# A change to a kernel

A Trainium2 kernel in raw Bass. Each change is traced through the code before it is run; then its result is given, and at the end why.

## The inputs

From the reference program:

~~~python
D_MODEL = 1024
BATCH = 1
SEQ = 256
DEPTH = 2
CHUNK = 64
N_META = 16
BLOCK = 128
N_MIXERS = 3
HEAD_DIM = 64
N_HEADS = D_MODEL // HEAD_DIM
N_KV_HEADS = 4
KV_GROUP = N_HEADS // N_KV_HEADS
KV_DIM = N_KV_HEADS * HEAD_DIM
WINDOW = 128
WINDOW_CHUNKS = WINDOW // CHUNK
ROPE_THETA = 10000.0
D_LRU = D_MODEL
LRU_BLOCK = 256
N_LRU_BLOCKS = D_LRU // LRU_BLOCK
CONV_WIDTH = 4
LRU_C = 8.0
D_FF = 2816
RMS_EPS = 1e-6
N_SB = len(range(0, DEPTH, N_MIXERS))
N_SWA = len(range(1, DEPTH, N_MIXERS))
N_LRU = len(range(2, DEPTH, N_MIXERS))
kernel_name = "hybrid_chunk_causal_sb_swa_rglru_macaron"
_drawn_inputs = setup_inputs
def setup_inputs(seed: int = 0) -> dict:
    key = jax.random.key(seed)
    ks = jax.random.split(key, 20)
    def nrm(k, shape, fan_in):
        return jax.random.normal(k, shape, jnp.float32) * fan_in ** -0.5
    u = jax.random.uniform(ks[18], (N_LRU, D_LRU), jnp.float32, minval=0.9, maxval=0.999)
    a_base = u ** (1.0 / LRU_C)
    lru_lambda = jnp.log(a_base) - jnp.log1p(-a_base)
    return {
        "x": jax.random.normal(ks[0], (BATCH, SEQ, D_MODEL), jnp.float32),
        "meta_tokens": jax.random.normal(ks[1], (N_META, D_MODEL), jnp.float32),
        "norm_g": 1.0 + 0.05 * jax.random.normal(ks[2], (DEPTH, 6, D_MODEL), jnp.float32),
        "ffn_w_gate": nrm(ks[3], (DEPTH, 2, D_MODEL, D_FF), D_MODEL),
        "ffn_w_up": nrm(ks[4], (DEPTH, 2, D_MODEL, D_FF), D_MODEL),
        "ffn_w_down": nrm(ks[5], (DEPTH, 2, D_FF, D_MODEL), D_FF),
        "sb_w_in": nrm(ks[6], (N_SB, D_MODEL, 3 * D_MODEL), D_MODEL),
        "sb_w_out": nrm(ks[7], (N_SB, D_MODEL, D_MODEL), D_MODEL),
        "swa_w_in": nrm(ks[8], (N_SWA, D_MODEL, D_MODEL + 2 * KV_DIM), D_MODEL),
        "swa_sinks": 0.5 * jax.random.normal(ks[9], (N_SWA, N_HEADS), jnp.float32),
        "swa_w_out": nrm(ks[10], (N_SWA, D_MODEL, D_MODEL), D_MODEL),
        "lru_w_in": nrm(ks[11], (N_LRU, D_MODEL, 2 * D_LRU), D_MODEL),
        "lru_conv_w": nrm(ks[12], (N_LRU, CONV_WIDTH, D_LRU), CONV_WIDTH),
        "lru_conv_b": 0.01 * jax.random.normal(ks[13], (N_LRU, D_LRU), jnp.float32),
        "lru_w_a": nrm(ks[14], (N_LRU, N_LRU_BLOCKS, LRU_BLOCK, LRU_BLOCK), LRU_BLOCK),
        "lru_b_a": 0.01 * jax.random.normal(ks[15], (N_LRU, D_LRU), jnp.float32),
        "lru_w_x": nrm(ks[16], (N_LRU, N_LRU_BLOCKS, LRU_BLOCK, LRU_BLOCK), LRU_BLOCK),
        "lru_b_x": 0.01 * jax.random.normal(ks[17], (N_LRU, D_LRU), jnp.float32),
        "lru_lambda": lru_lambda,
        "lru_w_out": nrm(ks[19], (N_LRU, D_LRU, D_MODEL), D_LRU),
    }
def setup_inputs(seed=0):
    import zlib
    import numpy as np
    out = dict(_drawn_inputs(seed))
    spreads = {}
    factors = {'swa_sinks': 8.0}
    for name, (base, spread) in spreads.items():
        noise = np.random.default_rng([zlib.crc32(name.encode()), seed]).standard_normal(out[name].shape)
        drawn = base * np.exp(spread * noise) if base else spread * noise
        out[name] = __import__('jax').numpy.asarray(drawn.astype(out[name].dtype))
    for name, factor in factors.items():
        out[name] = (out[name] * factor).astype(out[name].dtype)
    return out
~~~

## The kernel

This version passes the check below. Parts that the changes do not touch are left out, as marked.

~~~python
from contextlib import ExitStack
import numpy as np
import concourse.bass as bass
from concourse import mybir
P = 128
D = 1024
KT = D // P
SEQ = 256
META = 16
L = META + SEQ
DEPTH = 2
FF = 2816
HD = 64
NH = D // HD
NKV = 4
GROUP = NH // NKV
CHUNK = 64
THETA = 10000.0
EPS = 1e-6
SCALE = HD ** -0.5
HIDDEN = -1e30
PW = 2048
RAW_SLOTS = 2
SLOTS = 4
HALF = PW // 2
SB_KEY = [0, 128, L - P]
SB_Q0 = [0, 128, 256]
SB_COL = [16, 288, 0]
SB_W = 432
SB_PAD = P - 16
SW_TOKENS = [list(range(144)), list(range(META)) + list(range(80, L))]
SW_RUNS = [(0, 0, 144), (144, 0, META), (160, 80, 192)]
SW_KEYS = [len(t) for t in SW_TOKENS]
SW_COL = [0, 144]
SW_W = 352
SW_WIN = [(0, 0, 0), (0, 16, 112), (1, 0, 0), (1, 80, 48)]
SWA_PANELS = [4, 0, 1, 2, 3, 5]
SW_EXP, SW_LAG = 5, 8
CONST = {}
# ... lines 40 to 44 left out
CONST_W = _at
FEW = 2 * P
F32 = mybir.dt.float32
F32R = mybir.dt.float32r
ALU = mybir.AluOpType
ACT = mybir.ActivationFunctionType
AX = mybir.AxisListType
class Sub:
    def __init__(self, u, kind, g0, n_in, n_out, t_in, t_out):
        self.u, self.kind, self.g0, self.n_in, self.n_out = u, kind, g0, n_in, n_out
        self.layer, self.part = u // 3, u % 3
        self.pre = (self.layer * 6 + 2 * self.part) * KT
        self.post = self.pre + KT
        self.t_in, self.t_out = t_in, t_out
        self.factor = 1.0 if self.part == 1 else 0.5
        self.g_out = g0 + n_in
        self.end = g0 + n_in + n_out
def plan():
    subs, g = [], 0
    for u, (kind, n_in, n_out) in enumerate([("ffn", 22, 11), ("sb", 12, 4), ("ffn", 22, 11),
                                             ("ffn", 22, 11), ("swa", 6, 4), ("ffn", 22, 11)]):
        subs.append(Sub(u, kind, g, n_in, n_out, META if u == 5 else 0, META if u >= 4 else 0))
        g += n_in + n_out
    return subs, g
SUBS, PANELS = plan()
BANK_IN = [(0, 1), (2, 3), (4, 5), (6, 7)]
BANK_OUT = [4, 5, 6, 7, 0, 1, 2, 3]
BANK_POST, BANK_PRE = 6, 7
ROT_BANK = [4, 6, 4, 6, 4]
ROPE_AT = {0: 2, 3: 3, 6: 4}
HEAD = 3
def build(nc, x_in, meta_in, norm_g, w_gate, w_up, w_down, sb_w_in, sb_w_out,
          swa_w_in, swa_sinks, swa_w_out, const_in, out):
    ctx = ExitStack()
    with ctx:
        def sb(name, shape, dt=F32):
            return ctx.enter_context(nc.sbuf_tensor(name, shape, dt))
        def sem(name):
            return ctx.enter_context(nc.semaphore(name))
        ps = ctx.enter_context(nc.psum_tensor("ps", [P, 8, 512], F32))
# ... lines 85 to 91 left out
        fT = sb("fT", [P, KT, L])
        sq = sb("sq", [P, KT, L])
        gains = sb("gains", [P, DEPTH * 6 * KT])
        sinks = sb("sinks", [P, NH])
# ... lines 96 to 105 left out
        with ExitStack() as over:
            def ffn_sb(name, shape, dt=F32):
                return over.enter_context(nc.sbuf_tensor(name, shape, dt))
# ... lines 109 to 112 left out
        with ExitStack() as over:
            def mix_sb(name, shape, dt=F32):
                return over.enter_context(nc.sbuf_tensor(name, shape, dt))
# ... lines 116 to 119 left out
            sp = mix_sb("sp", [P, 2, SB_PAD + SB_W])
            w = mix_sb("w", [P, 3, SB_PAD + SB_W])
        with ExitStack() as over:
            def swa_sb(name, shape, dt=F32):
                return over.enter_context(nc.sbuf_tensor(name, shape, dt))
# ... lines 125 to 137 left out
            inv = swa_sb("inv", [P, 2, 2, GROUP])
        def cst(name, rows=P, a=0, b=None):
            lo, hi = CONST[name]
            return const[0:rows, lo + a:(hi if b is None else lo + b)]
        def spread(ap, n, t0):
            return ap[:, t0:L].unsqueeze(1).broadcast_to([P, n, L - t0])
        def x_rows(t):
            return t[:].rearrange("p a b -> p (a b)")[:, 0:2 * D].rearrange("p (a n) -> p a n", a=2)
        def meta_rows(t):
            return t[0:META].rearrange("p a b -> p (a b)")[:, 0:D]
# ... lines 148 to 157 left out
        x_turned = sem("x_turned")
# ... lines 159 to 164 left out
        f_sq = sem("f_sq")
        f_saved = sem("f_saved")
        f_saved2 = sem("f_saved2")
        f_acc = sem("f_acc")
        post_sum = sem("post_sum")
# ... lines 170 to 174 left out
        x_ready = sem("x_ready")
# ... lines 176 to 226 left out
        def steps(eng, n, body):
            if n >= 8:
                with eng.Fori(0, n // 4) as it:
                    for i in range(4):
                        body(i, it)
                rest = range(n // 4 * 4, n)
            else:
                rest = range(n)
            for i in rest:
                body(i, 0)
        def n_split(t):
            return min(t.n_out - 1, PANELS - t.g_out - SLOTS)
        block = ctx.enter_context(nc.Block())
        @block.sync
        def _(sp_eng):
            sp_eng.dma_start(x_rows(sq), x_in.rearrange("(a p) d -> p a d", p=P)).then_inc(x_landed, 16)
            def load(g, more, src):
                if g >= RAW_SLOTS:
                    sp_eng.wait_ge(lo_ready, 2 * (g - RAW_SLOTS + 1) + 2 * more)
                sp_eng.dma_start(raw[:, g % RAW_SLOTS, :].rearrange("p (k n) -> p k n", n=src.shape[-1]), src)\
                      .then_inc(raw_landed[g % RAW_SLOTS], 16)
            def columns(wt, i):
                return wt.rearrange("(k p) n -> p k n", p=P)[:, :, bass.ds(256 * i, 256)]
            def rows(wt, i):
                return wt.rearrange("(r c p) n -> p r c n", c=2, p=P)[:, bass.ds(i, 1)].rearrange(
                    "p r c n -> p (r c) n")
            def pairs(lo, n, body):
                with sp_eng.Fori(0, n // 2) as it:
                    for c in range(2):
                        body(lo + c, 2 * it, 2 * it + c)
                if n % 2:
                    body(lo + n - 1, 0, n - 1)
# ... lines 259 to 282 left out
            for n in range(4):
# ... lines 284 to 288 left out
                sp_eng.dma_start(out_v[a, :, 512 * half:512 * half + 512],
                                 x_rows(sq)[:, a, 512 * half:512 * half + 512]).then_inc(out_stored, 16)
            sp_eng.wait_ge(out_stored, 64)
        @block.gpsimd
        def _(pool):
            pool.wait_ge(proj_drained, 1)
            nc.gpsimd.memset(sp[:, :, 0:SB_PAD], 0.0).then_inc(pad_zero, 1)
            nc.gpsimd.memset(w[:, :, 0:SB_PAD], 0.0).then_inc(pad_zero, 1)
            pool.wait_ge(const_in_sem, 16)
            for b in range(5):
# ... lines 299 to 303 left out
                nc.gpsimd.tensor_tensor(rot_c[:], qkv[:, 2 * b:2 * b + 2, :],
                                        spread(cst("cos"), 2, 0), ALU.mult).then_inc(rc_ready, 1)
                if b == 2:
                    pool.wait_ge(proj_drained, drained_before[4] + 6)
# ... lines 308 to 316 left out
        def _(a):
            def conv_hi(g, it=0):
                if g >= PANELS:
                    return
                a.wait_ge(raw_landed[g % RAW_SLOTS], 16 * (g // RAW_SLOTS + 1) + 32 * it)
                if g >= SLOTS:
                    a.wait_ge(panel_done, g - SLOTS + 1 + 4 * it)
                for c in range(2):
                    part = slice(c * HALF, (c + 1) * HALF)
                    nc.scalar.copy(w_hi[:, g % SLOTS, part], raw[:, g % RAW_SLOTS, part]).then_inc(hi_ready, 1)
            def split_y(b):
                t0 = SUBS[b].t_in
                for d in range(KT):
                    a.wait_ge(x_ready, KT * b + d + 1)
                    nc.scalar.activation(y_hi[:, d, t0:L], xT[:, d, t0:L], ACT.Copy,
                                         scale=gains[:, SUBS[b].pre + d:SUBS[b].pre + d + 1]).then_inc(yh_ready, 1)
                    if b == 0 and d == 3:
                        conv_hi(0)
                if b == 0:
                    a.dma_start(const[:, FEW:CONST_W], const_in[:, FEW:CONST_W]).then_inc(const_in_sem, 16)
                    conv_hi(1)
                    conv_hi(2)
                for c in range(2):
                    nc.scalar.activation(fT[:, 4 * c:4 * c + 4, t0:L], xT[:, 4 * c:4 * c + 4, t0:L],
                                         ACT.Square).then_inc(x_sq, 1)
                conv_hi(SUBS[b].g0 + 3)
                a.wait_ge(pre_var, b + 1)
                nc.scalar.activation(pre_ln[:, t0:L], pre_ms[:, t0:L], ACT.Ln).then_inc(pre_log, 1)
                a.wait_ge(pre_log, b + 1)
                nc.scalar.activation(rms_inv[:, t0:L], pre_ln[:, t0:L], ACT.Exp, scale=-0.5).then_inc(rms_ready, 1)
                if SUBS[b].kind == "ffn":
                    nc.scalar.preload_act_table_set("silu_and_others")
            a.dma_start(const[:, 0:FEW], const_in[:, 0:FEW]).then_inc(few_landed, 16)
            a.dma_start(meta_rows(fT), meta_in).then_inc(x_landed, 16)
            a.dma_start(g_rows[:], norm_g.rearrange("l n (k p) -> (l n k) p", p=P)).then_inc(small_landed, 16)
            a.dma_start(s_row[:], swa_sinks).then_inc(small_landed, 16)
            nc.scalar.preload_act_table_set("natural_log_exp_and_others")
            a.wait_ge(small_T, 1)
            nc.scalar.copy(gains[:], ps[:, 7, 288:288 + 96]).then_inc(small_ready, 1)
            nc.scalar.copy(sinks[:], ps[:, 7, 384:384 + NH]).then_inc(small_ready, 1)
            a.wait_ge(small_ready, 2)
            split_y(0)
            for t in SUBS:
                if t.kind == "ffn":
                    base = pairs_before[t.u]
                    def in_step(i, it):
                        conv_hi(t.g0 + i + 4, it)
                        j = i // 2
                        if i % 2 == 0:
                            a.wait_ge(gate_ready, base + j + 1 + 2 * it)
                            nc.scalar.activation(act[:, j % 2, :, t.t_in:L], act[:, j % 2, :, t.t_in:L],
                                                 ACT.Silu).then_inc(silu_ready, 1)
                        else:
                            a.wait_ge(h_ready, base + j + 1 + 2 * it)
                            nc.scalar.copy(h_hi[:, bass.ds(2 * j + 4 * it, 2), t.t_in:L],
                                           hid[:, j % 2, :, t.t_in:L]).then_inc(hh_ready, 1)
                    steps(a, 22, in_step)
                elif t.kind == "sb":
                    steps(a, t.n_in, lambda i, it: conv_hi(t.g0 + i + 4, it))
                    for n in range(0, 6, 2):
                        a.wait_ge(v_turned, n + 1)
                        nc.scalar.copy(v_tok[:, n // 2, 0:512], ps[:, 2 + n, :]).then_inc(v_saved_a, 1)
                    for st in range(NH + 5):
# ... lines 380 to 382 left out
                        if 3 <= st < NH + 3:
                            h = st - 3
                            a.wait_ge(d_ready, h + 1)
                            nc.scalar.activation(w[:, h % 3, SB_PAD:], w[:, h % 3, SB_PAD:], ACT.Exp).then_inc(w_ready, 1)
                        if st < NH:
                            a.wait_ge(e_exp, st + 1)
# ... lines 389 to 405 left out
                    def exps(h):
                        gq, q = h // GROUP, h // GROUP % 2
                        if h % GROUP == 0:
                            a.wait_ge(snk_sum, gq + 1)
                            nc.scalar.activation(snk[:, q], snk[:, q], ACT.Exp).then_inc(snk_exp, 1)
                        for c in range(2):
                            k0, k1 = SW_COL[c], SW_COL[c] + SW_KEYS[c]
                            nc.scalar.activation(s[:, gq % 3, h % GROUP, k0:k1], s[:, gq % 3, h % GROUP, k0:k1],
                                                 ACT.Exp, bias=neg[:, q, c, h % GROUP:h % GROUP + 1],
                                                 accum_out=tot[:, q, c, h % GROUP:h % GROUP + 1]).then_inc(p_exp, 1)
                    def save_o(q):
                        a.wait_ge(o_done, NH + 2 * q + 2)
                        nc.scalar.copy(y_hi[:, q, META:L], ps[:, 6 + q % 2, 0:256]).then_inc(oh_ready, 1)
# ... lines 419 to 441 left out
                for n in range(3):
                    a.wait_ge(f_done, KT * k + 2 * n + 2)
                    b0 = BANK_OUT[2 * n]
                    nc.scalar.activation(sq[:, 2 * n:2 * n + 2, t0:L], ps[:, b0:b0 + 2, t0:L], ACT.Square)\
                        .then_inc(f_sq, 1)
                    nc.scalar.copy(fT[:, 2 * n:2 * n + 2, t0:L], ps[:, b0:b0 + 2, t0:L]).then_inc(f_saved, 1)
                for d in range(6, 8):
                    a.wait_ge(f_done, KT * k + d + 1)
                    nc.scalar.activation(sq[:, d, t0:L], ps[:, BANK_OUT[d], t0:L], ACT.Square).then_inc(f_sq, 1)
                a.wait_ge(post_var, k + 1)
                nc.scalar.activation(post_ln[:, t0:L], post_ms[:, t0:L], ACT.Ln,
# ... lines 453 to 457 left out
                else:
                    for n in range(0, 4, 2):
                        a.wait_ge(out_turned, n + 1)
                        nc.scalar.copy(x_rows(sq)[:, n // 2, 0:512], ps[:, n, :]).then_inc(out_a, 1)
        @block.vector
        def _(v):
            def conv_lo(g, it=0):
                if g >= PANELS:
                    return
                for c in range(2):
                    part = slice(c * HALF, (c + 1) * HALF)
                    v.wait_ge(hi_ready, 2 * g + c + 1 + 8 * it)
                    nc.vector.tensor_tensor(w_lo[:, g % SLOTS, part], raw[:, g % RAW_SLOTS, part],
                                            w_hi[:, g % SLOTS, part].bitcast(F32), ALU.subtract).then_inc(lo_ready, 1)
            def y_low(b, d):
                t0 = SUBS[b].t_in
                v.wait_ge(yh_ready, KT * b + d + 1)
                nc.vector.scalar_tensor_tensor(
                    out=y_lo[:, d, t0:L], in0=xT[:, d, t0:L],
                    scalar=gains[:, SUBS[b].pre + d:SUBS[b].pre + d + 1],
                    in1=y_hi[:, d, t0:L].bitcast(F32), op0=ALU.mult, op1=ALU.subtract).then_inc(yl_ready, 1)
            def pre_norm(b):
# ... lines 480 to 482 left out
                for n, m in enumerate((4, 2, 1)):
                    nc.vector.tensor_tensor(fT[:, 0:m, t0:L], fT[:, 0:m, t0:L], fT[:, m:2 * m, t0:L],
                                            ALU.add).then_inc(x_acc, 1)
                    v.wait_ge(x_acc, 3 * b + n + 1)
                conv_lo(t.g0 + 3)
                v.wait_ge(pre_sum, b + 1)
                nc.vector.tensor_scalar(pre_ms[:, t0:L], ps[:, BANK_PRE, t0:L], 1.0 / D, EPS,
                                        ALU.mult, ALU.add).then_inc(pre_var, 1)
                v.wait_ge(pre_var, b + 1)
                nc.vector.tensor_scalar(eps_ms[:, t0:L], pre_ms[:, t0:L], EPS, None, ALU.mult).then_inc(eps_ready, 1)
                v.wait_ge(eps_ready, b + 1)
                v.wait_ge(rms_ready, b + 1)
            for d in range(KT):
                v.wait_ge(x_turned, d + 1)
                nc.vector.tensor_copy(xT[:, d, :], ps[:, d, 0:L]).then_inc(x_ready, 1)
                if d == 0:
                    v.wait_ge(small_ready, 2)
                else:
                    y_low(0, d - 1)
                if d == 4:
                    conv_lo(0)
            y_low(0, KT - 1)
            conv_lo(1)
            conv_lo(2)
            pre_norm(0)
            for t in SUBS:
                if t.kind == "ffn":
                    base = pairs_before[t.u]
                    t0 = t.t_in
                    def in_step(i, it):
# ... lines 513 to 515 left out
                        if i % 2 == 0:
                            nc.vector.tensor_tensor(act[:, j % 2, :, t0:L], ps[:, b0:b0 + 2, t0:L],
                                                    spread(rms_inv, 2, t0), ALU.mult).then_inc(gate_ready, 1)
                            conv_lo(t.g0 + i + 4, it)
                        else:
                            v.wait_ge(silu_ready, base + j + 1 + 2 * it)
# ... lines 522 to 531 left out
                else:
                    def rope(b):
                        b0 = ROT_BANK[b]
                        v.wait_ge(rot_done, b + 1)
                        nc.vector.tensor_tensor(rot_s[:], ps[:, b0:b0 + 2, 0:L], spread(cst("sin"), 2, 0),
                                                ALU.mult).then_inc(rs_ready, 1)
                        v.wait_ge(rs_ready, b + 1)
                        v.wait_ge(rc_ready, b + 1)
                        nc.vector.tensor_tensor(qkv[:, 2 * b:2 * b + 2, :], rot_s[:], rot_c[:],
                                                ALU.add).then_inc(roped, 1)
                        v.wait_ge(roped, b + 1)
                    def drain(i, it):
                        b0 = BANK_IN[i % 4][0]
                        v.wait_ge(panel_done, t.g0 + i + 1 + 4 * it)
                        nc.vector.tensor_tensor(qkv[:, bass.ds(2 * i + 8 * it, 2), :], ps[:, b0:b0 + 2, 0:L],
                                                spread(rms_inv, 2, 0), ALU.mult).then_inc(proj_drained, 1)
                        if t.kind == "swa" and i == 3:
                            v.wait_ge(const_in_sem, 16)
                            rope(0)
                        if t.kind == "swa" and i == 4:
                            rope(1)
                        if t.kind == "sb" or i < 2:
                            conv_lo(t.g0 + i + 4, it)
                        elif i == 3:
                            conv_lo(t.g0 + 6)
                            conv_lo(t.g0 + 7)
                    steps(v, t.n_in, drain)
                if t.kind == "sb":
                    v.wait_ge(const_in_sem, 16)
                    for st in range(NH + 6):
                        if st == 2:
# ... lines 563 to 566 left out
                        if st < NH:
# ... lines 568 to 570 left out
                            nc.vector.scalar_tensor_tensor(out=z[:, st % 4], in0=ps[:, st % 2, 0:SB_W],
                                                           scalar=SCALE, in1=cst("mask_sb"), op0=ALU.mult,
                                                           op1=ALU.add).then_inc(z_ready, 1)
                            v.wait_ge(z_ready, st + 1)
                            if st >= 2:
# ... lines 576 to 579 left out
                        if 1 <= st < NH + 1:
# ... lines 581 to 584 left out
                            nc.vector.scalar_tensor_tensor(out=sp[:, h % 2, SB_PAD:], in0=z[:, h % 4], scalar=0.0,
                                                           in1=e[:, h % 2], op0=ALU.max,
                                                           op1=ALU.add).then_inc(sp_ready, 1)
                        if 3 <= st < NH + 3:
                            h = st - 3
# ... lines 590 to 599 left out
                elif t.kind == "swa":
                    v.wait_ge(const_in_sem, 16)
                    def mask_scores(h):
                        gq = h // GROUP
                        v.wait_ge(s_done, h + 1)
                        if gq >= 3:
                            v.wait_ge(pt_done, GROUP * (gq - 2))
                        nc.vector.scalar_tensor_tensor(out=s[:, gq % 3, h % GROUP], in0=ps[:, h % 4, 0:SW_W],
                                                       scalar=SCALE, in1=cst("mask_sw"), op0=ALU.mult,
                                                       op1=ALU.add).then_inc(s_ready, 1)
                    def maxima(gq, half):
                        q, hs = gq % 2, slice(2 * half, 2 * half + 2)
                        v.wait_ge(s_ready, GROUP * gq + 2 * half + 2)
                        for c in range(2):
                            nc.vector.tensor_reduce(top[:, q, c, hs],
                                                    s[:, gq % 3, hs, SW_COL[c]:SW_COL[c] + SW_KEYS[c]],
                                                    AX.X, ALU.max).then_inc(stat, 1)
                    def sink_maxima(gq):
                        q = gq % 2
                        v.wait_ge(stat, 5 * gq + 4)
                        sk = sinks[:, GROUP * gq:GROUP * gq + GROUP].unsqueeze(1).broadcast_to([P, 2, GROUP])
                        nc.vector.tensor_tensor(top[:, q], top[:, q], sk, ALU.max).then_inc(stat, 1)
                        v.wait_ge(stat, 5 * gq + 5)
                        nc.vector.tensor_scalar(neg[:, q], top[:, q], -1.0, None, ALU.mult).then_inc(top_ready, 1)
                        v.wait_ge(top_ready, gq + 1)
                        nc.vector.tensor_tensor(snk[:, q], neg[:, q], sk, ALU.add).then_inc(snk_sum, 1)
                    def normalise(gq, half):
                        q, hs = gq % 2, slice(2 * half, 2 * half + 2)
# ... lines 628 to 639 left out
                    def save_o(q):
                        v.wait_ge(oh_ready, 8 + q + 1)
                        nc.vector.tensor_tensor(y_lo[:, q, META:L], ps[:, 6 + q % 2, 0:256],
                                                y_hi[:, q, META:L].bitcast(F32), ALU.subtract).then_inc(ol_ready, 1)
                    for st in range(NH + SW_LAG + 3):
                        if st in ROPE_AT:
                            rope(ROPE_AT[st])
                        if st < NH:
                            mask_scores(st)
                        if st % GROUP == 2 and st < NH:
                            maxima(st // GROUP, 0)
                        if st % GROUP == 0 and 1 <= st // GROUP <= NKV:
                            maxima(st // GROUP - 1, 1)
                            sink_maxima(st // GROUP - 1)
                        if st % GROUP == 3 and 1 <= st // GROUP <= NKV:
                            normalise(st // GROUP - 1, 0)
                        if st % GROUP == 1 and 2 <= st // GROUP <= NKV + 1:
                            normalise(st // GROUP - 2, 1)
                        h = st - SW_LAG
                        if h >= 3 and (h - 3) % 2 == 0 and (h - 3) // 2 < NH // 2:
                            save_o((h - 3) // 2)
                    conv_lo(t.g_out + 2)
                    conv_lo(t.g_out + 3)
                steps(v, n_split(t), lambda i, it: conv_lo(t.g_out + i + 4, it))
                k, t0 = t.u, t.t_out
                v.wait_ge(f_sq, 5 * k + 2)
                nc.vector.tensor_tensor(sq[:, 0:2, t0:L], sq[:, 0:2, t0:L], sq[:, 2:4, t0:L],
                                        ALU.add).then_inc(f_acc, 1)
                v.wait_ge(f_acc, 2 * k + 1)
                nc.vector.tensor_tensor(sq[:, 0, t0:L], sq[:, 0, t0:L], sq[:, 1, t0:L], ALU.add).then_inc(f_acc, 1)
                for d in range(6, 8):
                    v.wait_ge(f_sq, 5 * k + d - 2)
                    nc.vector.tensor_copy(fT[:, d, t0:L], ps[:, BANK_OUT[d], t0:L]).then_inc(f_saved2, 1)
                v.wait_ge(post_sum, k + 1)
                if t.kind == "ffn":
                    nc.vector.scalar_tensor_tensor(out=post_ms[:, t0:L], in0=ps[:, BANK_POST, t0:L],
                                                   scalar=1.0 / D, in1=eps_ms[:, t0:L], op0=ALU.mult,
                                                   op1=ALU.add).then_inc(post_var, 1)
                else:
                    nc.vector.tensor_scalar(post_ms[:, t0:L], ps[:, BANK_POST, t0:L], 1.0 / D, EPS,
                                            ALU.mult, ALU.add).then_inc(post_var, 1)
                v.wait_ge(post_ready, k + 1)
                v.wait_ge(f_saved, 3 * k + 3)
                v.wait_ge(f_saved2, 2 * k + 2)
                def u_of(d):
                    if d < KT:
                        if d >= 2:
                            v.wait_ge(x_ready, KT * (k + 1) + d - 1)
                        nc.vector.tensor_tensor(scaled[:, d % 2, t0:L], fT[:, d, t0:L], post_f[:, t0:L],
                                                ALU.mult).then_inc(u_ready, 1)
                u_of(0)
                for d in range(KT):
                    u_of(d + 1)
                    v.wait_ge(u_ready, KT * k + d + 1)
                    nc.vector.scalar_tensor_tensor(out=xT[:, d, t0:L], in0=scaled[:, d % 2, t0:L],
                                                   scalar=gains[:, t.post + d:t.post + d + 1],
                                                   in1=xT[:, d, t0:L], op0=ALU.mult,
                                                   op1=ALU.add).then_inc(x_ready, 1)
                    if t.u < 5 and d >= 1:
                        y_low(t.u + 1, d - 1)
                if t.u < 5:
                    y_low(t.u + 1, KT - 1)
                    pre_norm(t.u + 1)
                else:
                    for n in range(1, 4, 2):
                        v.wait_ge(out_turned, n + 1)
                        nc.vector.tensor_copy(x_rows(sq)[:, n // 2, 512:1024], ps[:, n, :]).then_inc(out_d, 1)
        @block.tensor
        def _(pe):
            def three(dst, slot, col, yh, yl, first, last):
                pc = slice(col, col + P)
                nc.tensor.matmul(dst, w_lo[:, slot, pc], yh, start=first, stop=False)
                nc.tensor.matmul(dst, w_hi[:, slot, pc], yh, start=False, stop=False)
                return nc.tensor.matmul(dst, w_hi[:, slot, pc], yl, start=False, stop=last)
            pe.wait_ge(few_landed, 16)
            pe.wait_ge(x_landed, 32)
            for d in range(KT):
                if d == 2:
                    pe.wait_ge(small_landed, 32)
                    nc.tensor.transpose(ps[:, 7, 288:288 + 96], g_rows[:], cst("ident", 96, 0, 96))
                    nc.tensor.matmul(ps[:, 7, 384:384 + NH], cst("ones", 1), s_row[:], start=True, stop=True)\
                        .then_inc(small_T, 1)
                if d == 7:
                    pe.wait_ge(small_ready, 2)
                nc.tensor.transpose(ps[:, d, 0:META], meta_rows(fT)[:, P * d:P * d + P], cst("ident", META, 0, META))
                for c in range(2):
                    mm = nc.tensor.transpose(ps[:, d, META + P * c:META + P * c + P],
                                             x_rows(sq)[:, c, P * d:P * d + P], cst("ident"))
                mm.then_inc(x_turned, 1)
            for t in SUBS:
                t0 = t.t_in
                head = HEAD if t.u else 1
                for k in range(KT):
                    if k == KT - 1 and t.u:
                        pe.wait_ge(x_acc, 3 * t.u + 3)
                        nc.tensor.matmul(ps[:, BANK_PRE, t0:L], cst("ones"), fT[:, 0, t0:L],
                                         start=True, stop=True).then_inc(pre_sum, 1)
                    pe.wait_ge(yh_ready, KT * t.u + k + 1)
                    if k < KT - 1:
                        for i in range(head):
                            g = t.g0 + i
                            if k in (0, 4):
                                pe.wait_ge(lo_ready, 2 * g + 1 + k // 4)
                            for c in range(2):
                                dst = ps[:, BANK_IN[i][c], t0:L]
                                pc = slice(256 * k + P * c, 256 * k + P * c + P)
                                nc.tensor.matmul(dst, w_lo[:, g % SLOTS, pc], y_hi[:, k, t0:L],
                                                 start=(k == 0), stop=False)
                                nc.tensor.matmul(dst, w_hi[:, g % SLOTS, pc], y_hi[:, k, t0:L],
                                                 start=False, stop=False)
                        pe.wait_ge(yl_ready, KT * t.u + k + 1)
                        for i in range(head):
                            g = t.g0 + i
                            for c in range(2):
                                pc = slice(256 * k + P * c, 256 * k + P * c + P)
                                nc.tensor.matmul(ps[:, BANK_IN[i][c], t0:L], w_hi[:, g % SLOTS, pc],
                                                 y_lo[:, k, t0:L], start=False, stop=False)
                    else:
                        pe.wait_ge(yl_ready, KT * t.u + k + 1)
# ... lines 759 to 764 left out
                def in_panel(i, it):
                    g = t.g0 + i
                    pe.wait_ge(lo_ready, 2 * g + 2 + 8 * it)
                    if i < 3:
                        pass
                    elif i == 3:
                        pe.wait_ge(pre_var, t.u + 1)
                    elif t.kind == "ffn":
                        done, n = (gate_ready, h_ready)[i % 2], pairs_before[t.u] + (i - 4) // 2 + 1
                        pe.wait_ge(done, n + 2 * it)
                    else:
                        pe.wait_ge(proj_drained, drained_before[t.u] + i - 3 + 4 * it)
                    for c in range(2):
                        for k in range(KT):
                            mm = three(ps[:, BANK_IN[i % 4][c], t0:L], g % SLOTS, 256 * k + P * c,
                                       y_hi[:, k, t0:L], y_lo[:, k, t0:L], k == 0, k == KT - 1)
                    mm.then_inc(panel_done, 1)
                def rotate(b):
                    if b == 0:
                        pe.wait_ge(const_in_sem, 16)
                    pe.wait_ge(proj_drained, drained_before[4] + (3, 4, 4, 4, 5)[b])
                    if b >= 2:
                        pe.wait_ge(rs_ready, b - 1)
                    for c in range(2):
                        mm = nc.tensor.matmul(ps[:, ROT_BANK[b] + c, 0:L], cst("rot"), qkv[:, 2 * b + c, :],
                                              start=True, stop=True)
                    mm.then_inc(rot_done, 1)
                for i in range(head, 3):
                    in_panel(i, 0)
                if t.u == 0:
                    pe.wait_ge(x_acc, 3)
                    nc.tensor.matmul(ps[:, BANK_PRE, t0:L], cst("ones"), fT[:, 0, t0:L],
                                     start=True, stop=True).then_inc(pre_sum, 1)
                in_panel(3, 0)
                if t.kind == "swa":
                    rotate(0)
                    in_panel(4, 0)
                    rotate(1)
                    in_panel(5, 0)
                else:
                    steps(pe, t.n_in - 4, lambda i, it: in_panel(i + 4, it))
                if t.kind == "sb":
                    qd = drained_before[t.u]
                    def scores(h):
                        r = slice(HD * (h % 2), HD * (h % 2) + HD)
                        if h >= 2:
                            pe.wait_ge(z_ready, h - 1)
                        for n in (2, 0, 1):
                            k0, width = SB_KEY[n], max(L - SB_Q0[n], P)
                            queries = qkv[r, h // 2:h // 2 + 2, :].rearrange("p a t -> p (a t)")
                            mm = nc.tensor.matmul(ps[:, h % 2, SB_COL[n]:SB_COL[n] + width],
                                                  qkv[r, KT + h // 2, k0:k0 + P],
                                                  queries[:, SB_Q0[n]:SB_Q0[n] + width], start=True, stop=True)
                        mm.then_inc(z_done, 1)
                    def running_sums(h):
                        pe.wait_ge(sp_ready, h + 1)
                        if h >= 2:
                            pe.wait_ge(d_ready, h - 1)
                        else:
                            pe.wait_ge(v_saved_a, 1)
                            pe.wait_ge(v_saved_d, 1)
                        for n, m in ((2, 2), (0, 0), (0, 1), (0, 2), (1, 1), (1, 2)):
                            at, src = SB_COL[n] + SB_Q0[m] - SB_Q0[n], SB_PAD + SB_COL[m]
                            back = SB_PAD if m == 2 and n < 2 else 0
                            width = max(L - SB_Q0[m], P) - back
                            mm = nc.tensor.matmul(ps[:, 2 + h % 2, at - back:at + width],
                                                  cst("tri" if m == n else "ones"),
                                                  sp[:, h % 2, src - back:src + width],
                                                  start=(m == n), stop=(m == 2), skip_group_check=True)
                        mm.then_inc(c_done, 1)
                    def values(h):
                        pe.wait_ge(w_ready, h + 1)
                        q = h // 2
                        if h == 0:
                            pe.wait_ge(v_saved_a, 3)
                            pe.wait_ge(v_saved_d, 3)
                        if q >= 2:
                            pe.wait_ge(ol_ready, q - 1)
                        r = slice(HD * (h % 2), HD * (h % 2) + HD)
                        for n in range(3):
                            back = SB_PAD if n == 2 else 0
                            src = SB_PAD + SB_COL[n]
                            mm = nc.tensor.matmul(ps[r, 4 + q % 2, SB_Q0[n] - back:L],
                                                  v_tok[:, n, HD * h:HD * h + HD],
                                                  w[:, h % 3, src - back:src + L - SB_Q0[n]],
                                                  start=(n == 0), stop=(n == 2), skip_group_check=True)
                        mm.then_inc(o_done, 1)
                    pe.wait_ge(const_in_sem, 16)
# ... lines 853 to 869 left out
                elif t.kind == "swa":
                    def scores(h):
                        r = slice(HD * (h % 2), HD * (h % 2) + HD)
                        kv = h // GROUP
                        if h % 4 == 0:
                            pe.wait_ge(roped, 2 + h // 4)
                            pe.wait_ge(kd_ready, 12)
                        if h >= 4:
                            pe.wait_ge(s_ready, h - 3)
                        for c in range(2):
                            mm = nc.tensor.matmul(ps[:, h % 4, SW_COL[c]:SW_COL[c] + SW_KEYS[c]],
                                                  qkv[r, 2 + h // 2, META + P * c:META + P * c + P],
                                                  kd[r, kv, SW_COL[c]:SW_COL[c] + SW_KEYS[c]], start=True, stop=True)
                        mm.then_inc(s_done, 1)
                    def turn(h):
                        pr = s[:, h // GROUP % 3, h % GROUP]
                        pe.wait_ge(p_ready, 2 * h + 2)
                        if h >= 2:
                            pe.wait_ge(pt_saved, h - 1)
                        elif h == 0:
                            pe.wait_ge(rs_ready, 5)
                        for n, (c, k0, _) in enumerate(SW_WIN):
                            mm = nc.tensor.transpose(ps[:, 4 + h % 2, P * n:P * n + P],
                                                     pr[:, SW_COL[c] + k0:SW_COL[c] + k0 + P], cst("ident"))
                        mm.then_inc(pt_done, 1)
                    def values(h):
                        q = h // 2
                        r = slice(HD * (h % 2), HD * (h % 2) + HD)
                        vc = slice(HD * (h // GROUP), HD * (h // GROUP) + HD)
                        pe.wait_ge(pt_saved, h + 1)
                        if h == 0:
                            pe.wait_ge(v_saved_a, 5)
                        if q >= 2:
                            pe.wait_ge(ol_ready, 8 + q - 1)
                        for n, (c, _, zero) in enumerate(SW_WIN):
                            mm = nc.tensor.matmul(ps[r, 6 + q % 2, P * c:P * c + P], vt[:, n, vc],
                                                  p_t[:, h % 2, P * n:P * n + P], start=(zero == 0),
                                                  stop=(zero > 0))
                        mm.then_inc(o_done, 1)
                    def turn_v():
                        pe.wait_ge(win_ready, 4)
                        pe.wait_ge(rs_ready, 4)
                        for n in range(4):
                            for c in range(2):
                                at = 256 * (n % 2) + P * c
                                mm = nc.tensor.transpose(ps[:, 6 + n // 2, at:at + P], v_win[:, c, n, :], cst("ident"))
                            if n % 2:
                                mm.then_inc(v_turned, 1)
                    rotate(2)
                    rotate(3)
                    pe.wait_ge(proj_drained, drained_before[4] + 6)
                    for st in range(NH + SW_LAG + 1):
                        if st < NH:
                            scores(st)
                        if st == 2:
                            rotate(4)
                        if st == 4:
                            turn_v()
                        if 0 <= st - SW_LAG < NH:
                            turn(st - SW_LAG)
                        if st - SW_LAG >= 1:
                            values(st - SW_LAG - 1)
                t0 = t.t_out
                src_hi, src_lo = (h_hi, h_lo) if t.kind == "ffn" else (y_hi, y_lo)
                def out_panel(i, it, first=False, last=False):
                    g = t.g_out + i
                    pe.wait_ge(lo_ready, 2 * g + 2 + 8 * it)
                    if t.kind == "ffn":
                        pe.wait_ge(hl_ready, pairs_before[t.u] + i + 1 + 4 * it)
                    elif first:
                        pe.wait_ge(ol_ready, 8 if t.kind == "sb" else 16)
                    for d in range(KT):
                        if first and t.kind == "ffn" and d % 2 == 0:
                            pe.wait_ge((gate_ready, h_ready)[d // 2 % 2], pairs_before[t.u] + 10 + d // 4)
                        for c in range(2):
                            mm = three(ps[:, BANK_OUT[d], t0:L], g % SLOTS, D * c + P * d,
                                       src_hi[:, 2 * i + c + 8 * it, t0:L], src_lo[:, 2 * i + c + 8 * it, t0:L],
                                       first and c == 0, last and c == 1)
                        if last:
                            mm.then_inc(f_done, 1)
                            if d == 6:
                                post_sums(0, 4)
                    if last:
                        post_sums(5, 6, 7)
                    else:
                        mm.then_inc(panel_done, 1)
                def post_sums(*tiles):
                    for d in tiles:
                        if d == 0:
                            pe.wait_ge(f_acc, 2 * t.u + 2)
                            pe.wait_ge(f_saved, 3 * t.u + 2)
                        else:
                            pe.wait_ge(f_sq, 5 * t.u + (3 if d < 6 else d - 2))
                        mm = nc.tensor.matmul(ps[:, BANK_POST, t0:L], cst("ones"), sq[:, d, t0:L],
                                              start=(d == 0), stop=(d == 7))
                        if d == 5:
                            mm.then_inc(panel_done, 1)
                    if d == 7:
                        mm.then_inc(post_sum, 1)
                out_panel(0, 0, first=True)
                steps(pe, t.n_out - 2, lambda i, it: out_panel(i + 1, it))
                out_panel(t.n_out - 1, 0, last=True)
            for n in range(4):
                for c in range(4):
                    d = 4 * (n % 2) + c
                    pe.wait_ge(x_ready, KT * 6 + d + 1)
                    mm = nc.tensor.transpose(ps[:, n, P * c:P * c + P],
                                             xT[:, d, META + P * (n // 2):META + P * (n // 2) + P], cst("ident"))
                mm.then_inc(out_turned, 1)
_INS = ["x", "meta_tokens", "norm_g", "ffn_w_gate", "ffn_w_up", "ffn_w_down", "sb_w_in", "sb_w_out",
# ... lines 980 to 982 left out
    def part(name):
        lo, hi = CONST[name]
        return c[:, lo:hi]
# ... lines 986 to 1007 left out
def kernel(**inputs):
# ... lines 1009 to 1014 left out
    for name in _INS:
        a = _np.ascontiguousarray(inputs[name])
        arrays[f"in_{name}_dram"] = a
        args.append(nc.dram_tensor(f"in_{name}_dram", a.shape, _mybir.dt.from_np(a.dtype), kind="ExternalInput").ap())
    c = constants()
    arrays["const_dram"] = c
    args.append(nc.dram_tensor("const_dram", c.shape, F32, kind="ExternalInput").ap())
    args.append(nc.dram_tensor("out_0_dram", (1, SEQ, D), F32, kind="ExternalOutput").ap())
# ... lines 1023 to 1027 left out
~~~

## The check

Each version is built for the chip and then run in the instruction-level simulator with its race detector on. The run must end, and the outputs must be finite and agree with the reference within bounds. A version can fail by a data race, a semaphore race, a deadlock, NaN or inf, wrong values, a read of memory that it has not written, or a refusal by the build. The simulator fills memory that was never written with NaN and refuses most reads of bytes that still belong to an earlier tile.

## Change 1, to the kernel above

~~~diff
--- before.py
+++ after.py
@@ -71,7 +71,7 @@
 BANK_OUT = [4, 5, 6, 7, 0, 1, 2, 3]
 BANK_POST, BANK_PRE = 6, 7
 ROT_BANK = [4, 6, 4, 6, 4]
-ROPE_AT = {0: 2, 3: 3, 6: 4}
+ROPE_AT = {2: 3, 5: 4}
 HEAD = 3
 def build(nc, x_in, meta_in, norm_g, w_gate, w_up, w_down, sb_w_in, sb_w_out,
           swa_w_in, swa_sinks, swa_w_out, const_in, out):
@@ -330,8 +330,6 @@
                     a.wait_ge(x_ready, KT * b + d + 1)
                     nc.scalar.activation(y_hi[:, d, t0:L], xT[:, d, t0:L], ACT.Copy,
                                          scale=gains[:, SUBS[b].pre + d:SUBS[b].pre + d + 1]).then_inc(yh_ready, 1)
-                    if b == 0 and d == 3:
-                        conv_hi(0)
                 if b == 0:
                     a.dma_start(const[:, FEW:CONST_W], const_in[:, FEW:CONST_W]).then_inc(const_in_sem, 16)
                     conv_hi(1)
@@ -351,6 +349,7 @@
             a.dma_start(g_rows[:], norm_g.rearrange("l n (k p) -> (l n k) p", p=P)).then_inc(small_landed, 16)
             a.dma_start(s_row[:], swa_sinks).then_inc(small_landed, 16)
             nc.scalar.preload_act_table_set("natural_log_exp_and_others")
+            conv_hi(0)
             a.wait_ge(small_T, 1)
             nc.scalar.copy(gains[:], ps[:, 7, 288:288 + 96]).then_inc(small_ready, 1)
             nc.scalar.copy(sinks[:], ps[:, 7, 384:384 + NH]).then_inc(small_ready, 1)
@@ -492,6 +491,7 @@
                 nc.vector.tensor_scalar(eps_ms[:, t0:L], pre_ms[:, t0:L], EPS, None, ALU.mult).then_inc(eps_ready, 1)
                 v.wait_ge(eps_ready, b + 1)
                 v.wait_ge(rms_ready, b + 1)
+            conv_lo(0)
             for d in range(KT):
                 v.wait_ge(x_turned, d + 1)
                 nc.vector.tensor_copy(xT[:, d, :], ps[:, d, 0:L]).then_inc(x_ready, 1)
@@ -499,8 +499,6 @@
                     v.wait_ge(small_ready, 2)
                 else:
                     y_low(0, d - 1)
-                if d == 4:
-                    conv_lo(0)
             y_low(0, KT - 1)
             conv_lo(1)
             conv_lo(2)
@@ -550,6 +548,7 @@
                             rope(0)
                         if t.kind == "swa" and i == 4:
                             rope(1)
+                            rope(2)
                         if t.kind == "sb" or i < 2:
                             conv_lo(t.g0 + i + 4, it)
                         elif i == 3:
@@ -665,7 +664,11 @@
                 v.wait_ge(f_sq, 5 * k + 2)
                 nc.vector.tensor_tensor(sq[:, 0:2, t0:L], sq[:, 0:2, t0:L], sq[:, 2:4, t0:L],
                                         ALU.add).then_inc(f_acc, 1)
-                v.wait_ge(f_acc, 2 * k + 1)
+                v.wait_ge(f_acc, 3 * k + 1)
+                v.wait_ge(f_sq, 5 * k + 3)
+                nc.vector.tensor_tensor(sq[:, 0:2, t0:L], sq[:, 0:2, t0:L], sq[:, 4:6, t0:L],
+                                        ALU.add).then_inc(f_acc, 1)
+                v.wait_ge(f_acc, 3 * k + 2)
                 nc.vector.tensor_tensor(sq[:, 0, t0:L], sq[:, 0, t0:L], sq[:, 1, t0:L], ALU.add).then_inc(f_acc, 1)
                 for d in range(6, 8):
                     v.wait_ge(f_sq, 5 * k + d - 2)
@@ -689,13 +692,16 @@
                                                 ALU.mult).then_inc(u_ready, 1)
                 u_of(0)
                 for d in range(KT):
-                    u_of(d + 1)
+                    if d > 0:
+                        u_of(d + 1)
                     v.wait_ge(u_ready, KT * k + d + 1)
                     nc.vector.scalar_tensor_tensor(out=xT[:, d, t0:L], in0=scaled[:, d % 2, t0:L],
                                                    scalar=gains[:, t.post + d:t.post + d + 1],
                                                    in1=xT[:, d, t0:L], op0=ALU.mult,
                                                    op1=ALU.add).then_inc(x_ready, 1)
-                    if t.u < 5 and d >= 1:
+                    if d == 0:
+                        u_of(1)
+                    elif t.u < 5:
                         y_low(t.u + 1, d - 1)
                 if t.u < 5:
                     y_low(t.u + 1, KT - 1)
@@ -735,6 +741,8 @@
                         nc.tensor.matmul(ps[:, BANK_PRE, t0:L], cst("ones"), fT[:, 0, t0:L],
                                          start=True, stop=True).then_inc(pre_sum, 1)
                     pe.wait_ge(yh_ready, KT * t.u + k + 1)
+                    if t.u == 0 and k == 0:
+                        pe.wait_ge(x_ready, 2)
                     if k < KT - 1:
                         for i in range(head):
                             g = t.g0 + i
@@ -800,6 +808,7 @@
                     rotate(0)
                     in_panel(4, 0)
                     rotate(1)
+                    rotate(2)
                     in_panel(5, 0)
                 else:
                     steps(pe, t.n_in - 4, lambda i, it: in_panel(i + 4, it))
@@ -915,14 +924,12 @@
                                 mm = nc.tensor.transpose(ps[:, 6 + n // 2, at:at + P], v_win[:, c, n, :], cst("ident"))
                             if n % 2:
                                 mm.then_inc(v_turned, 1)
-                    rotate(2)
                     rotate(3)
+                    rotate(4)
                     pe.wait_ge(proj_drained, drained_before[4] + 6)
                     for st in range(NH + SW_LAG + 1):
                         if st < NH:
                             scores(st)
-                        if st == 2:
-                            rotate(4)
                         if st == 4:
                             turn_v()
                         if 0 <= st - SW_LAG < NH:
@@ -947,25 +954,22 @@
                                        first and c == 0, last and c == 1)
                         if last:
                             mm.then_inc(f_done, 1)
-                            if d == 6:
-                                post_sums(0, 4)
                     if last:
-                        post_sums(5, 6, 7)
+                        post_sums()
                     else:
                         mm.then_inc(panel_done, 1)
-                def post_sums(*tiles):
-                    for d in tiles:
+                def post_sums():
+                    pe.wait_ge(f_saved, 3 * t.u + 2)
+                    for d in (6, 7, 0):
                         if d == 0:
-                            pe.wait_ge(f_acc, 2 * t.u + 2)
-                            pe.wait_ge(f_saved, 3 * t.u + 2)
+                            pe.wait_ge(f_acc, 3 * t.u + 3)
                         else:
-                            pe.wait_ge(f_sq, 5 * t.u + (3 if d < 6 else d - 2))
+                            pe.wait_ge(f_sq, 5 * t.u + d - 2)
                         mm = nc.tensor.matmul(ps[:, BANK_POST, t0:L], cst("ones"), sq[:, d, t0:L],
-                                              start=(d == 0), stop=(d == 7))
-                        if d == 5:
+                                              start=(d == 6), stop=(d == 0))
+                        if d == 6:
                             mm.then_inc(panel_done, 1)
-                    if d == 7:
-                        mm.then_inc(post_sum, 1)
+                    mm.then_inc(post_sum, 1)
                 out_panel(0, 0, first=True)
                 steps(pe, t.n_out - 2, lambda i, it: out_panel(i + 1, it))
                 out_panel(t.n_out - 1, 0, last=True)
~~~

### Trace

1. The hunks in diff order.
 - `ROPE_AT`: rope(3) moves to st 2 and rope(4) to st 5; entry 2 is dropped.
 - `split_y`: `conv_hi(0)` leaves d 3 and goes ahead of `a.wait_ge(small_T, 1)` (raw, w_hi, hi_ready).
 - Vector: `conv_lo(0)` leaves d 4 and goes before the xT loop (w_lo, lo_ready).
 - `drain`: `rope(2)` follows `rope(1)` at i 4 (rot_s, rot_c, qkv[4:6], roped).
 - f_acc: three increments per unit in place of two; sq[4:6] is folded by Vector.
 - `u_of(1)`: now after the d 0 update of xT.
 - PE: new `pe.wait_ge(x_ready, 2)` at unit 0, k 0.
 - `rotate(2)` goes before `in_panel(5, 0)`; `rotate(4)` goes before the st loop (banks 4,5).
 - `post_sums`: tiles 6, 7, 0 only, after all eight d; panel_done rides on d 6.

2. conv_hi(0) early. It waits `raw_landed[0]` at 16, from a sync-queue load whose `load` has no lo_ready wait for g 0. It precedes small_T, but PE's small_T needs only few_landed, x_landed and small_landed, whose DMAs ACT issued earlier. Nothing there needs hi_ready. The hi_ready order stays panel 0, 1, 2, so `2 * g + c + 1` still names the right half. Scalar copy is filler in every table set per the Trainium skill's "ScalarE: Activation LUTs", so the preloaded set serves it.

3. conv_lo(0) early. Vector waits hi_ready 1 and 2, which depend only on the raw DMA. PE may fill transposes meanwhile; at d 7 it waits small_ready 2, which ACT gives after conv_hi(0). No cycle appears. load(2) needs lo_ready 2, so raw slot 0 is overwritten only after both subtractions finish, and each of those followed its hi copy.

4. What did the old place of conv_lo(0) protect? Unit 0 has head 1, so k 0 writes `BANK_IN[0]` = banks 0 and 1, which hold x transposes d 0 and d 1. Formerly lo_ready 1 came after the copies d 0 to 4. Now lo_ready 1 can come before any copy, and yh_ready 1 proves only the copy of d 0. Does PE hit bank 1 while Vector still reads it? The new `x_ready` 2 is met by Vector's copy of d 1, and Vector alone increments x_ready. That covers both banks. Panel 1 waits lo_ready 4, from conv_lo(1), which Vector issues after y_low(7), which follows yh_ready 8 and hence x_ready 8; banks 2 to 7 are free. lo_ready 2 at k 4 is for the second half of the panel, still correct.

5. rotate(2) and rope(2). rotate(2) writes banks 4,5 and reads qkv[4], qkv[5]. It waits proj_drained base+4, so panel 2 is drained, and rs_ready 1, so rope(0) has read banks 4,5. PE order is in_panel(3), rotate(0), in_panel(4), rotate(1), rotate(2), in_panel(5). Vector order is drain 3, rope(0), drain 4, rope(1), rope(2), drain 5. drain 4 needs in_panel(4), which precedes rotate(1). rotate(1) needs proj_drained 4, from drain 3. rope(2) needs rot_done 3, which no longer sits behind panel 5. in_panel(5) writes banks 2,3, not 4,5.

6. Could rope(2) hang on Pool? It waits rc_ready 3. The Pool loop increments rc_ready for b 2 and only then meets `pool.wait_ge(proj_drained, drained_before[4] + 6)`. That wait needs drain 5, which sits behind rope(2), but rc_ready 3 has already been given, so the printed lines make no cycle. Lines 299 to 303 are left out and carry the waits ahead of each product; no claim is made about them. rot_s is reused only after `roped` b+1, and the in-place qkv write follows both rot_done and rc_ready.

7. rotate(3) and rotate(4). rotate(3): banks 6,7, rs_ready 2 from rope(1). rotate(4): banks 4,5, rs_ready 3 from rope(2), proj_drained 5 from drain 4. Both are reached without any mask_scores, so PE gets to scores(0). The scores use banks 0 to 3 after proj_drained 6, so no overlap.

8. The st loop. st 0: scores(0) needs roped 2. st 2: Vector does rope(3) before mask_scores(2); it needs rc_ready 4, from Pool after drain 5. st 4: scores(4) needs s_ready 1 and roped 3, already given in drain; turn_v needs rs_ready 4 before writing banks 6,7, given at Vector st 2. st 5: rope(4) needs rot_done 5, issued before the loop. st 8: scores(8) needs roped 4, and turn(0) needs rs_ready 5 for banks 4,5. st 12: scores(12) needs roped 5. The `roped`, `s_ready` and `rs_ready` counts all come from earlier Vector steps.

9. f_acc and sq. ACT gives five f_sq per unit: tiles 0-1, 2-3, 4-5, 6, 7. Unit 0: the first add follows f_sq 2; the second waits f_acc 1 and f_sq 3 and reads sq[4:6]; the third waits f_acc 2 and gives f_acc 3. Unit 5: base 15, waits 16 and 17, PE waits 18. PE's `3 * t.u + 3` agrees. The sum is (0+2+4)+(1+3+5) plus tiles 6 and 7: all eight once. Every printed f_acc wait was rescaled.

10. post_sums. Bank 6 held d 2; `f_saved` 3u+2 covers the copy of d 2,3, and that bank's Square precedes the copy on ACT, a strict FIFO per the skill's TensorE page; the later f_sq wait (5u+4) strengthens it. start is on d 6, the first issued, and stop on d 0, the last; post_sum rides on the last. One group only in bank 6 at that time. f_acc 3u+3 needs f_sq 3, which needs f_done of d 5, already issued.

11. panel_done now follows f_sq 5u+4. Can ACT be stuck before giving it? In units 0 to 4 the split phase converts up to end+2, needing panel_done end-1. The first conversion needing the last panel is `conv_hi(SUBS[b].g0 + 3)` in split_y, after all f_sq of the unit on the printed lines. Exactly one increment per last panel remains, and PE's matmuls complete in program order, so it still covers the panel's weight reads.

12. u_of. d 0 uses scaled[0]; u_of(1) writes scaled[1] without a wait, as d < 2. Its last reader is the previous unit's d 7 update, whose x_ready led to yh_ready and y_low(7), so it is complete. u_of(2) at d 1 waits x_ready 8(k+1)+1, the d 0 update. y_low runs for d 1 to 7 with d-1, then 7: all eight.

13. The riskiest new access is PE's k 0 write to bank 1 with lo_ready early; `pe.wait_ge(x_ready, 2)` closes it. The residue is the Pool waits in the omitted lines and a hidden f_acc wait. The forecast is a pass.

Verdict before the run: it passes the check (chance of passing: 88 in 100).

### Result

The version passed the check.

## Why change 1 passed

A near version failed with a data race:

~~~text
PsumBankConflict: PSUM bank conflict (core 0): PE WRITE(ps) and the earlier DVE READ(ps) both use PSUM bank 1, partitions 0-31, and nothing orders them: the earlier instruction is DVE instruction #4 and engine PE is only synchronized with DVE instructions through #3.
Prior Instruction I-1547 : DVE TensorCopy wait:S[x_turned]>=2 out=[dt.float32@xT_set+272:[[2176, 128], [1, 272]]] in=[dt.float32@ps_set+512:[[4096, 128], [1, 272]]]  update:S[x_ready]++1
[cut]
~~~

From that version to this one (the hunks that bear on the fault; 2 others are left out):

~~~diff
--- before.py
+++ after.py
@@ -742,4 +742,6 @@
                                          start=True, stop=True).then_inc(pre_sum, 1)
                     pe.wait_ge(yh_ready, KT * t.u + k + 1)
+                    if t.u == 0 and k == 0:
+                        pe.wait_ge(x_ready, 2)
                     if k < KT - 1:
                         for i in range(head):
~~~

The riskiest place is the first matmul of unit 0. Moving `conv_lo(0)` ahead of the transposed-x copies lets `lo_ready` reach 1 before any copy, so it no longer shows that bank 1 has been read. With `head` 1, k 0 writes `BANK_IN[0]`, banks 0 and 1. `yh_ready` 1 follows `x_ready` 1, which covers only the copy of d 0 out of bank 0. The copy of d 1 reads bank 1, and the added `pe.wait_ge(x_ready, 2)` holds PE until that copy is done.

The near version's message names exactly this pair: a PE write and the DVE TensorCopy waiting `S[x_turned]>=2`, reading at `ps_set+512`, PSUM bank 1, with PE synchronized only through the DVE instruction before it. Of the lines that differ, the guarded `x_ready` wait is the one that orders that pair.

In the kernel before the change, `conv_lo(0)` stood after the copy of d 4 on the same engine, so `lo_ready` 1 implied the bank 1 copy.

The rule is the PSUM page's: two engines on one bank and quadrant at once collide, so the accesses need a semaphore between them; the message applies it to this pair.

On a chip. No chip run of this version is shown, and a pass in the simulator leaves that open.

The trace in hindsight. The forecast was right. Step 4 decided it: banks 0 and 1, `yh_ready` 1 proving only d 0, and `x_ready` 2 covering d 1; the near version's message names that access.

Step 11 holds: in units 0 to 4 the split phase's last conversion, panel `end`+2, waits `panel_done` at `end`+2-4+1, which is `end`-1, a count given by panel `end`-2. Step 2 is false in one detail: ACT did not issue all of those DMAs, since one of the two that `x_landed` 32 counts is the load of x, which the sync queue issues first and without a wait; its conclusion stands, because that load does not need `hi_ready` either.

Step 6 rested on left-out Pool lines and said so; step 13's doubt about those waits and a hidden `f_acc` wait is settled for the simulator by the pass.

To carry over. When a producer's increment is moved earlier on its engine, list what else waiters had inferred from its old place, such as a PSUM bank already read, and find the wait that now orders it.
